# A change to a kernel

A Trainium2 kernel in raw Bass. Each change is traced through the code before it is run; then its result is given, and at the end why.

## The inputs

From the reference program:

~~~python
D_MODEL = 1024
BATCH = 1
SEQ = 512
DEPTH = 1
CHUNK = 64
Q_BLOCK = 128
HEAD_DIM = 64
N_HEADS_SB = 8
N_HEADS_FOX = 8
D_SB = N_HEADS_SB * HEAD_DIM
D_FOX = N_HEADS_FOX * HEAD_DIM
N_BRANCH = 2
IN_SIZES = (D_SB, D_SB, D_SB, D_SB,
            D_FOX, D_FOX, D_FOX, D_FOX,
            N_HEADS_FOX,
            N_BRANCH * D_MODEL)
D_IN = sum(IN_SIZES)
EPS = 1e-6
NEG_BIG = -1e30
QBLK = 128
MEM_LEN = 256
POOL_WIDTH = D_MODEL // 4
POOL_GROUPS = 4
POOL_GDIM = POOL_WIDTH // POOL_GROUPS
POOL_WINDOWS = (2, 4, 8, 16)
RWKV_WIDTH = D_MODEL // 4
RWKV_HEAD = 64
RWKV_HEADS = RWKV_WIDTH // RWKV_HEAD
D_DECAY_LORA = 64
D_AAA_LORA = 64
D_GATE_LORA = 128
RWKV_COLS = 3 * RWKV_WIDTH + D_DECAY_LORA + D_AAA_LORA + D_GATE_LORA
RWKV_SPLITS = tuple(int(i) for i in np.cumsum(
    [RWKV_WIDTH, RWKV_WIDTH, RWKV_WIDTH, D_DECAY_LORA, D_AAA_LORA]))
RWKV_GN_EPS = 64e-5
DIFF_WIDTH = D_MODEL // 2
DIFF_HEADS = 4
DIFF_VDIM = DIFF_WIDTH // DIFF_HEADS
XA_HEADS = 4
def setup_inputs(seed=0):
    out = dict(first_inputs(seed))
    for name, value in second_inputs(seed + 1).items():
        if name != "x":
            out[name + "_2"] = value
    return out
def setup_inputs(seed=0):
    import zlib
    import numpy as np
    out = dict(_drawn_inputs(seed))
    spreads = {}
    factors = {'norm_g': 5.339,
     'b_gate': 8.0,
     'mix_norm_g_2': 2.917,
     'pool_scale_2': 7.451,
     'rwkv_w2_2': 6.956,
     'rwkv_a0_2': 5.845,
     'rwkv_k_k_2': 6.152,
     'rwkv_k_a_2': 4.048,
     'rwkv_ln_w_2': 8.0,
     'rwkv_ln_b_2': 8.0,
     'diff_q_norm_2': 6.779,
     'diff_k_norm_2': 6.87,
     'diff_lk1_2': 4.647,
     'diff_lk2_2': 5.248,
     'diff_subln_2': 5.928,
     'xa_norm_g_2': 8.0,
     'mem_norm_g_2': 8.0,
     'xa_q_norm_2': 8.0,
     'xa_k_norm_2': 8.0,
     'ffn_norm_g_2': 12.575,
     'ffn_conv_b_2': 17.718}
    for name, (base, spread) in spreads.items():
        noise = np.random.default_rng([zlib.crc32(name.encode()), seed]).standard_normal(out[name].shape)
        drawn = base * np.exp(spread * noise) if base else spread * noise
        out[name] = __import__('jax').numpy.asarray(drawn.astype(out[name].dtype))
    for name, factor in factors.items():
        out[name] = (out[name] * factor).astype(out[name].dtype)
    return out
~~~

## The kernel

This version passes the check below. Parts that the changes do not touch are left out, as marked.

~~~python
from contextlib import ExitStack
import numpy as np
import concourse.bass as bass
from concourse import mybir
F32 = mybir.dt.float32
F32R = mybir.dt.float32r
BF16 = mybir.dt.bfloat16
ACT = mybir.ActivationFunctionType
ALU = mybir.AluOpType
P = 128
T = 512
D = 1024
KD = D // P
# ... lines 14 to 16 left out
FFN = 2816
KF = FFN // P
# ... lines 19 to 26 left out
SLOTS_A, SLOTS_B = 4, 3
XA_HEADS = 4
CHUNK = 64
NCH = T // CHUNK
POOL_WINDOWS = (2, 4, 8, 16)
PAD = 16
# ... lines 33 to 38 left out
RAW = 3
HI = 2
PIECES = 4
SIDE_PARTS = (0, 6, 12, 16)
CHUNK_F = KD * 256
ADA_RING = 4
ADA_COLS, GATE_COLS = 2 * D, D
ADA_AFTER = ((), (0,), (1,), (2, 3), (4,), (5, 6, 7), (), ())
EARLY_CHUNKS = 15
# ... lines 48 to 54 stand in the diff
               ("pool_scale", 2), ("mu", 8), ("w0", 2), ("a0", 2), ("k_k", 2), ("k_a", 2), ("r_k", 2),
               ("ln_w", 2), ("ln_b", 2), ("dq_g", 1), ("dk_g", 1), ("lq", 2), ("lk", 2), ("subln", 1),
               ("xa_g", 8), ("mem_g", 8), ("xq_g", 2), ("xk_g", 2), ("ffn_g", 8), ("conv_w", 66),
# ... lines 58 to 73 left out
def shape_constants():
# ... lines 75 to 102 left out
    put("restart", np.broadcast_to(tok % CHUNK != 0, (P, T)))
# ... lines 104 to 106 left out
    j = np.arange(T)[None, :] - (T - P)
    dist = -np.abs(t - j).astype(np.float64)
    seen = (j < 0) | (j // CHUNK <= t // CHUNK)
# ... lines 110 to 116 stand in the diff
            if name not in sems:
                sems[name] = ctx.enter_context(nc.semaphore(name))
            return sems[name]
        class Ring:
            def __init__(self, name, banks):
                self.filled = sem(f"{name}_filled")
                self.ids = {}
                self.use(banks)
            def use(self, banks):
                self.banks = banks
                self.turn = 0
            def take(self, pe, key):
                b = self.banks[self.turn % len(self.banks)]
                self.turn += 1
                if tiles[b]:
                    pe.wait_ge(moved[b], tiles[b])
                if b in second_of:
                    pe.wait_ge(moved[second_of[b][0]], second_of[b][1])
                    del second_of[b]
                tiles[b] += 1
                self.ids[key] = len(self.ids), b, tiles[b]
                return bank[b]
            def full(self, eng, key):
                eng.wait_ge(self.filled, self.ids[key][0] + 1)
                return bank[self.ids[key][1]]
            def out(self, key):
                return moved[self.ids[key][1]]
            def wait_out(self, eng, key):
                eng.wait_ge(moved[self.ids[key][1]], self.ids[key][2])
        class PairRing(Ring):
            def take(self, pe, key):
                b = self.banks[self.turn % len(self.banks)]
                self.turn += 1
                for i in range(2):
                    if tiles[b + i]:
                        pe.wait_ge(moved[b + i], tiles[b + i])
                tiles[b] += 1
                second_of[b + 1] = b, tiles[b]
                self.ids[key] = len(self.ids), b, tiles[b]
                return bank[b], bank[b + 1]
            def full(self, eng, key):
                eng.wait_ge(self.filled, self.ids[key][0] + 1)
                return two_banks[self.ids[key][1]]
# ... lines 160 to 168 left out
        def sb_both(name, *dims):
            with nc.sbuf_tensor(name, [P, int(np.prod(dims))], F32) as plain:
                pass
            return view(plain[:, :], dims), sb(name + "_low", *dims, kind=F32R)
        w_raw, w_lo = sb_both("weights", KD * F_WIDE + (RAW - 1) * CHUNK_F)
        w_hi = sb("weights_high", KD * F_WIDE + (HI - 1) * CHUNK_F, kind=F32R)
# ... lines 175 to 178 left out
        xres = sb("xres", KD, T)
# ... lines 180 to 190 left out
        with nc.sbuf_tensor("arena", [P, ARENA], F32) as arena:
            pass
        def at(a, *dims):
            n = int(np.prod(dims))
            assert a + n <= ARENA, (a, n)
            return view(arena[:, a:a + n], dims)
        def at_r(name, a, *dims):
            n = int(np.prod(dims))
            assert a + n <= ARENA, (a, n)
            with ExitStack() as held:
                if a:
                    held.enter_context(nc.sbuf_tensor(name + "_below", [P, a], F32))
                part = held.enter_context(nc.sbuf_tensor(name, [P, n], F32R))
            return view(part[:, :], dims)
# ... lines 205 to 227 left out
        qb, kb, vb = at(6144, 4, T), at(8192, 4, T), at(10240, 4, T)
# ... lines 229 to 272 left out
        DEC = (24, 48)
        RESTART = MIX_AT + 1024
        mix_raw = [at(RESTART, T)] + [at(9248 + 512 * m, T) for m in range(1, 4)]
        mix_lo = [v[:, m, :] for v in (at_r("mix_low_a", 5152, 4, T),) for m in range(4)] + \
            [at_r("mix_low_b", RESTART, T)] + [v[:, m, :] for v in (at_r("mix_low_c", 9760, 3, T),) for m in range(3)]
        mix_hi = [v[:, m, :] for v in (at_r("mix_high_a", 7200, 4, T),) for m in range(4)] + \
            [v[:, m, :] for v in (at_r("mix_high_b", V[1] + 2048, 3, T),) for m in range(3)] + [at_r("mix_high_c", 9248, T)]
        POOL_SPLITS, MIX_SPLITS, MIX_ORDER = (0, 1, 4, 5, 6), (2, 3, 7), (0, 1, 4, 5, 6, 2, 3, 7)
        kx, vx = at(5152, 8, MEM), at(0, 2, D)
        qx = at(17440, 8, T)
        ox_raw = [at(2048, 4, T), at(7200, 4, T)]
        ox_lo = [at_r("xa_low_a", 2048, 4, T), at_r("xa_low_b", 7200, 4, T)]
        ox_hi = at_r("xa_high", 11296, 8, T)
# ... lines 286 to 293 stand in the diff
        bank = [whole[b // 2][:, T * (b % 2):T * (b % 2 + 1)] for b in range(8)]
        moved = [sem(f"bank{b}_moved") for b in range(8)]
        tiles = [0] * 8
        second_of = {}
        M = Ring("main", [0, 1, 2, 3])
        F = Ring("side", [7])
# ... lines 300 to 303 left out
        TR = Ring("turn", [4, 5])
        PV = Ring("mix", [6, 7])
        NORM_RING = (M, M, PV, PV, PV, PV)
        SQ = ([bank[6], bank[7]], [bank[6], bank[7]]) + ([sq[:, 0, :], sq[:, 1, :]],) * 4
        rms_first, h_first = bank[6], [bank[7], bank[4]]
        loaded = [sem(f"weights{s}_loaded") for s in range(RAW)]
        used = [sem(f"weights{s}_used") for s in range(RAW)]
        chunk_end = []
# ... lines 312 to 318 stand in the diff
        def raw_of(c):
            return h_slots[0][c] if c < 2 else slot_of(w_raw, c % RAW, width_of(c))
        def lo_of(c):
            return h_slots[1][c] if c < 2 else slot_of(w_lo, c % RAW, width_of(c))
        def hi_of(c):
            return h_slots[2][c % 2] if c in (0, 1, 4, 5) else slot_of(w_hi, c % HI, width_of(c))
        def hi_holder(c):
# ... lines 326 to 331 stand in the diff
            return v.rearrange("q a c n -> q a (c n)")
        def half(v, i):
            return v[:, :, 256 * i:256 * (i + 1)]
# ... lines 335 to 345 left out
        def _(pe):
            free_slot = []
            def mm(o, lhsT, rhs, start, stop, signal=None, skip=False):
                ins = nc.tensor.matmul(o, lhsT, rhs, start=start, stop=stop, skip_group_check=skip)
                if signal is not None:
                    ins.then_inc(signal, 1)
                elif free_slot:
                    ins.then_inc(used[free_slot.pop()], 1)
            def turn(o, i, signal=None, rows=P):
                ins = nc.tensor.transpose(o, i, ident[0:rows, 0:rows])
                if signal is not None:
                    ins.then_inc(signal, 1)
            def next_chunk(k, cols):
                c = len(chunk_end)
                chunk_end.append(("used", c % RAW, c // RAW + 1))
                return c % RAW, [v[:, 0:k * cols].rearrange("p (k n) -> p k n", k=k) for v in (hi_of(c), lo_of(c))]
            def split_ready(k, nk):
                c, piece = len(chunk_end) - 1, -(-(k + 1) * PIECES // nk)
                if k == 0 or piece > -(-k * PIECES // nk):
                    pe.wait_ge(sem("weights_split"), PIECES * c + piece)
            def mm3(o, left, right, first, last, signal=None):
                mm(o, left[0], right[0], first, False)
                mm(o, left[0], right[1], False, False)
                mm(o, left[1], right[0], False, last, signal)
            chunk = [None]
            def project(key, tiles, nk, rhs, n, ready=None, cols=256, after=None, first=0):
                for m in range(first, first + tiles):
# ... lines 373 to 375 left out
                    slot, w = chunk[0]
# ... lines 377 to 390 left out
            def side_part(key, m, part):
                first, last = SIDE_PARTS[part], SIDE_PARTS[part + 1]
# ... lines 393 to 396 left out
                slot, w = chunk[0]
                for i in range(first, last):
                    if key == "vb":
                        half, k = divmod(i, KD)
# ... lines 401 to 413 left out
            def project_rows(key, first, last, lhs, blocks, wide=256):
                for i in range(first, last):
# ... lines 416 to 419 left out
                    slot, w = chunk[0]
# ... lines 421 to 542 left out
            def side(i):
                tile, part = divmod(i, 2)
                key, m = ("vb", tile) if tile < 4 else ("zb", tile - 4) if tile < 8 else ("g", tile - 8)
# ... lines 546 to 708 left out
            def twisted(o, col, lhs, rhs, outward, signal=None):
                for c in range(NB):
                    for hh, p in ((0, 0), (0, 1), (1, 1 - outward), (1, outward)):
                        near, far = slice(CHUNK * p, CHUNK * (p + 1)), slice(CHUNK * (p ^ hh), CHUNK * ((p ^ hh) + 1))
                        rows, cols = (near, far) if outward else (far, near)
# ... lines 714 to 815 left out
            def mixed_in(pair, first, last):
                if first == 0:
                    slot, w = next_chunk(KD, 256)
# ... lines 819 to 821 left out
                slot, hi, lo = mixed_banks[pair][0:3]
                for mi in range(2):
                    o, cols = mixed_banks[pair][3 + mi], slice(P * mi, P * (mi + 1))
# ... lines 825 to 894 left out
            for j in range(KF // 2):
                for half in range(2):
                    slot, w = next_chunk(KD, 256)
                    for mi in range(2):
                        o = M.take(pe, ("up", 2 * j + mi, half))
                        for k in range(KD):
                            if mi == 0:
                                split_ready(k, KD)
                            if j == 0 and half == 0 and mi == 0:
                                h_ready(3)(k)
                            mm3(o, [p_[:, k, P * mi:P * (mi + 1)] for p_ in w], h(k), k == 0, k == KD - 1,
                                M.filled if k == KD - 1 else None)
                        if j == 0 and half == 0 and mi == 0:
# ... lines 908 to 926 stand in the diff
            def link(ins):
                links[0] += 1
                ins.then_inc(sem("act_link"), 1)
                act.wait_ge(sem("act_link"), links[0])
            chunks = [0]
            def full(key):
                return (F if key in F.ids else M).full(act, key)
            def split_weights(part=0, parts=1):
# ... lines 935 to 941 stand in the diff
                if part == 0:
                    act.wait_ge(*loaded_of(c))
                    if hi_holder(c) is not None:
                        end = chunk_end[hi_holder(c)]
                        if end[0] == "used":
                            act.wait_ge(used[end[1]], end[2])
                        else:
# ... lines 949 to 954 stand in the diff
            def high(hi, raw, done):
                nc.scalar.activation(hi, raw, ACT.Copy).then_inc(done, 1)
            def squares(n, src, width, ready, after=None, tiles_=range(KD)):
# ... lines 958 to 968 left out
            def inverse_rms(n, width, to=rms):
# ... lines 970 to 974 left out
                nc.scalar.activation(to[:, 0:width], to[:, 0:width], ACT.Exp, scale=-0.5).then_inc(sem("rms_ready"), 1)
            def move(key, dst, src=None, ring_=M, scale=None):
                o = ring_.full(act, key)
                s_ = o if src is None else src(o)
                if scale is None:
                    nc.scalar.activation(dst, s_, ACT.Copy).then_inc(ring_.out(key), 1)
                elif isinstance(scale, float):
                    nc.scalar.activation(dst, s_, ACT.Copy, scale=scale).then_inc(ring_.out(key), 1)
# ... lines 983 to 1058 left out
            act.dma_start(vx_kept, vx0).then_inc(sem("keys_kept"), 16)
            for i, name in enumerate(("ident", "mask_strict", "mask_incl")):
                high(masks[:, i, :], con(name), sem("masks"))
# ... lines 1062 to 1075 left out
            def rows_out(key, dst, first=0, last=2 * NB):
                for i in range(first, last):
                    c, b = divmod(i, NB)
                    if c == 0:
                        o = M.full(act, (key, c, b))
                        nc.scalar.activation(f_cols[:, b, :], o[:, 256:F_WIDE], ACT.Copy).then_inc(sem("f_cols"), 1)
                        act.wait_ge(sem("f_cols"), b + 1)
                    move((key, c, b), dst[:, b, 256 * c:256 * (c + 1)], lambda o: o[:, 0:256])
                    if b == NB - 1:
                        split_weights()
            for m in range(4):
                move(("qa", m), qa[:, m, :], scale=HEAD ** -0.5)
                split_after(m)
            for _ in range(2):
# ... lines 1090 to 1095 stand in the diff
            act.wait_ge(sem("keys_kept"), 32)
            for m in range(4):
                silu("a", m)
# ... lines 1099 to 1106 left out
            M.wait_out(act, "f")
            link(nc.scalar.activation(fa, fx, ACT.Abs))
            link(nc.scalar.activation(fa, fa, ACT.Exp, scale=-1.0))
# ... lines 1110 to 1115 stand in the diff
                    c, half = divmod(m, 2)
                    move(("vb", m), vb[:, 2 * half:2 * half + 2, 256 * c:256 * (c + 1)],
                         lambda o: o.rearrange("p (b n) -> p b n", b=2), F)
                else:
                    move(("zb", m - 4), gated["b"][:, m - 4, :], None, F)
            def stick_step(i):
# ... lines 1122 to 1138 left out
                if i == 1:
                    act.wait_ge(sem("nF_ready"), 1)
                    act.dma_start(nF_kept, nF[0:HEADS, :]).then_inc(sem("nF_stored"), 16)
                if i == 4:
                    act.wait_ge(sem("nF_stored"), 16)
                    act.dma_start(nF_bc[0], nF_kept[0:2, :].partition_broadcast(P)).then_inc(sem("nF0_loaded"), 16)
# ... lines 1145 to 1162 left out
            def fox_step(i):
# ... lines 1164 to 1177 left out
                if i in (5, 9):
                    pair = i // 4 + 1
                    M2.wait_out(act, ("b", NB * (pair - 1) - 1))
                    act.dma_start(nF_bc[pair % 2], nF_kept[2 * pair:2 * pair + 2, :].partition_broadcast(P))\
                        .then_inc(sem(f"nF{pair % 2}_loaded"), 16)
# ... lines 1183 to 1190 left out
            for i in range(2 * N + LAG):
                if i < N + 2:
                    stick_step(i)
                if i == N + 1:
                    act.wait_ge(sem("silu"), 8)
                    act.dma_start(nF_bc[1], nF_kept[2:4, :].partition_broadcast(P)).then_inc(sem("nF1_loaded"), 16)
                if i >= N:
# ... lines 1198 to 1203 stand in the diff
            for _ in range(2):
                split_weights()
            for m in range(KD):
                act.wait_ge(sem("merged_raw"), m + 1)
                high(merged_hi[m], merged_raw[:, m, :], sem("merged_hi"))
                if m % 4 == 3:
                    split_weights()
            def between_blocks(k):
                act.wait_ge(sem("h_raw"), KD + k + 1)
                high(h_hi[:, k, :], h_raw[:, k, :], sem("h_hi"))
                split_after(k)
            squares(2, xres, T, lambda k: M.wait_out(act, ("wo", k)), between_blocks)
            act.dma_start(at(MIX_AT, DIFF_COL - MIX_COL), consts_in[:, MIX_COL:DIFF_COL]).then_inc(sem("mix_loaded"), 16)
            inverse_rms(2, T)
            squares(3, xres, T, lambda k: act.wait_ge(sem("x2_ready"), k + 1))
            act.dma_start(x2_kept, xres).then_inc(sem("x2_stored"), 16)
# ... lines 1220 to 1434 left out
            def memory_step(i):
# ... lines 1436 to 1447 left out
                if 0 <= n < N and n % NB == NB - 1:
                    PV.wait_out(act, ("yx", n))
                    for m in (2 * (n // NB), 2 * (n // NB) + 1):
                        high(ox_hi[:, m, :], ox_raw[m // 4][:, m % 4, :], sem("xa_hi"))
# ... lines 1452 to 1459 left out
            def before_ffn(k):
                act.wait_ge(sem("h_raw"), 3 * KD + k + 1)
                high(h_hi[:, k, :], h_raw[:, k, :], sem("h_hi"))
                split_after(k)
            squares(5, xres, T, lambda k: M.wait_out(act, ("xo", k)), before_ffn)
            inverse_rms(5, T)
            nc.scalar.preload_act_table_set("gelu_and_others")
            for j in range(KF // 2 + 1):
                if j:
                    split_weights()
                if j < KF // 2:
# ... lines 1471 to 1486 stand in the diff
            tt, ts, stt = nc.vector.tensor_tensor, nc.vector.tensor_scalar, nc.vector.scalar_tensor_tensor
            def link(ins):
                links[0] += 1
                ins.then_inc(sem("dve_link"), 1)
                dve.wait_ge(sem("dve_link"), links[0])
            def add_square(n, k, width):
# ... lines 1493 to 1495 left out
                if k == 0:
                    if n:
                        NORM_RING[n - 1].full(dve, ("norm", n - 1))
                    nc.vector.tensor_copy(acc[:, 0:width], s_).then_inc(sem("squares_added"), 1)
                else:
                    dve.wait_ge(sem("squares_added"), i)
                    tt(acc[:, 0:width], acc[:, 0:width], s_, ALU.add).then_inc(sem("squares_added"), 1)
            def low(lo, raw, hi, done):
                return tt(lo, raw, hi.bitcast(F32), ALU.subtract).then_inc(done, 1)
# ... lines 1505 to 1509 left out
            def low_h(n, k, lo, raw, hi):
                dve.wait_ge(sem("h_hi"), KD * n + k + 1)
                low(lo[:, k, :], raw[:, k, :], hi[:, k, :], sem("h_ready"))
# ... lines 1513 to 1518 left out
            for k in range(KD):
                dve.wait_ge(sem("memory_hi"), k + 1)
                stt(memn_lo[:, k, :], mem_raw[:, k, :], par("mem_g", k), memn_hi[:, k, :].bitcast(F32),
                    ALU.mult, ALU.subtract).then_inc(sem("memory_ready"), 1)
# ... lines 1523 to 1595 left out
            def stick_step(i):
# ... lines 1597 to 1605 left out
                if i < N:
# ... lines 1607 to 1611 left out
                    for hh in range(2):
                        v = w[:, hh, ::-1]
                        ins = nc.vector.tensor_tensor_scan(v, ones(end), v, 0.0, ALU.mult, ALU.add)
# ... lines 1615 to 1622 left out
            def fox_step(i):
# ... lines 1624 to 1628 left out
                if i < N:
# ... lines 1630 to 1638 left out
                    for hh in range(2):
                        c = 8 + 2 * (i % SLOTS_B) + hh
                        ins = nc.vector.tensor_tensor_reduce(pairs[:, i % SLOTS_B, hh, 0:end], o[:, hh, 0:end],
# ... lines 1642 to 1645 left out
                if 0 <= n < N:
# ... lines 1647 to 1650 left out
                    for hh in range(2):
                        w = pairs[:, n % SLOTS_B, hh, 0:end]
                        ins = ts(w, w, small[:, 48 + c + hh:49 + c + hh], None, ALU.mult)
# ... lines 1654 to 1676 left out
            def residual(key, n, extra=None, gate=None):
                for m in range(KD + 1):
                    if m < KD:
                        o = M.full(dve, (key, m))
                        if gate is not None:
                            ins = stt(xres[:, m, :], o, gate(m), xres[:, m, :], ALU.mult, ALU.add)
                        else:
                            ins = tt(xres[:, m, :], o, xres[:, m, :], ALU.add)
                        ins.then_inc(M.out((key, m)), 1)
                        if extra is not None:
                            extra(m)
                    if m >= 1 and n is not None:
                        add_square(n, m - 1, T)
                if extra is not None:
                    extra(KD)
# ... lines 1692 to 1752 left out
            for j in range(2):
# ... lines 1754 to 1763 left out
                for part in range(2):
# ... lines 1765 to 1767 left out
                    ins = tt(d, d, u[rows, PAD:], ALU.subtract)
# ... lines 1769 to 1795 left out
            def distances(i):
                if 0 <= i < N:
# ... lines 1798 to 1804 left out
                    for cp in range(2):
                        c = 8 + 2 * (i % 3) + cp
                        ins = nc.vector.tensor_tensor_reduce(dslot[i % 3][:, cp, 0:end], o[:, cp, 0:end],
# ... lines 1808 to 1881 left out
            for c in range(1, NCH - 1):
                o = C[1].full(dve, ("S", c))
                for j in range(2):
                    ins = stt(St[j][:, c + 1, :], o[:, j, 0:CHUNK], small[:, DEC[j] + c:DEC[j] + c + 1], H0[j][:, c, :],
                              ALU.mult, ALU.add)
                    ins.then_inc(C[1].out(("S", c)) if j else sem("state0"), 1)
# ... lines 1888 to 1939 left out
            def memory_step(i):
# ... lines 1941 to 1951 left out
                for n in (i - 5, i - 6):
                    if 0 <= n < N and n % NB == NB - 1:
                        m = 2 * (n // NB) + i - 5 - n
                        dve.wait_ge(sem("xa_hi"), m + 1)
                        low(ox_lo[m // 4][:, m % 4, :], ox_raw[m // 4][:, m % 4, :], ox_hi[:, m, :], sem("xa_split"))
# ... lines 1957 to 1967 left out
            def ffn_input(m):
                if m < KD:
                    M.wait_out(dve, ("xo", m))
                    ts(h_raw[:, m, :], xres[:, m, :], par("ffn_g", m), None, ALU.mult).then_inc(sem("h_raw"), 1)
# ... lines 1972 to 1976 left out
            for j in range(KF // 2 + 1):
                if j < KF // 2:
                    for mi in range(2):
                        m = 2 * j + mi
                        a, c = conv_in[:, m % 3, :], gact_raw[:, m, :]
                        if m >= 3:
                            dve.wait_ge(sem("conv"), m - 2)
                        o = M.full(dve, ("up", m, 0))
                        tt(a[:, 2:T + 2], o, rms[:, :], ALU.mult).then_inc(M.out(("up", m, 0)), 1)
                        M.wait_out(dve, ("up", m, 0))
                        link(ts(c, a[:, 0:T], par("conv_w", m), par("conv_b", m), ALU.mult, ALU.add))
                        link(stt(c, a[:, 1:T + 1], par("conv_w", KF + m), c, ALU.mult, ALU.add))
# ... lines 1989 to 1996 stand in the diff
                        dve.wait_ge(sem("gelu"), m + 1)
# ... lines 1998 to 2004 stand in the diff
                for c in range(first, last):
                    n = width_of(c) // PIECES
                    for i in range(PIECES):
                        cols = slice(n * i, n * (i + 1))
                        pool.wait_ge(sem("weights_hi"), PIECES * c + i + 1)
                        nc.gpsimd.tensor_tensor(lo_of(c)[:, cols], raw_of(c)[:, cols], hi_of(c)[:, cols].bitcast(F32),
# ... lines 2011 to 2017 stand in the diff
            for j in range(2):
                ins = nc.gpsimd.memset(pool_u[:, j, 0:PAD], 0.0)
            ins.then_inc(sem("pads_zero"), 1)
            core = chunk_end.index(("dq", 7)) + 4
            low_weights(mixers + HI, core)
# ... lines 2023 to 2031 left out
            for n, k in enumerate(POOL_SPLITS):
                if n == len(POOL_SPLITS) - 1:
                    low_weights(core, core + 1)
                pool.wait_ge(sem("mixers_hi"), n + 1)
                nc.gpsimd.tensor_tensor(mix_lo[k], ycat03[:, k, :] if k < 4 else mix_raw[k - 4], mix_hi[k].bitcast(F32),
                                        ALU.subtract).then_inc(sem("heads_split"), 1)
            up = chunk_end.index(("up", 1, 0))
            low_weights(core + 1, up + HI)
            pool.wait_ge(sem("h_raw"), 3 * KD + 1)
# ... lines 2041 to 2047 stand in the diff
            sp.dma_start(mem_raw, mem_in).then_inc(sem("mem_loaded"), 16)
            def chunk_in(c):
                if c >= 2 + RAW:
                    sp.wait_ge(used[c % RAW], c // RAW)
                sp.dma_start(raw_of(c), with_f_in if c == WITH_F else stream_in[c]).then_inc(loaded_of(c)[0], 16)
            def ada_in_(k):
                if k >= ADA_RING:
                    sp.wait_ge(sem("ada_used"), k - ADA_RING + 1)
                sp.dma_start(ada_w[:, k % ADA_RING, :], ada_in[k, :, 0:ADA_COLS])\
                    .then_inc(sem(f"ada{k % ADA_RING}_loaded"), 16)
            def gate_in(k):
                if k >= ADA_RING:
                    sp.wait_ge(sem("gate_used"), k - ADA_RING + 1)
                sp.dma_start(gate_w[:, k % ADA_RING, :], ada_in[k, :, ADA_COLS:])\
                    .then_inc(sem(f"gate{k % ADA_RING}_loaded"), 16)
            chunk_in(0)
            sp.dma_start(consts[:, :], consts_in[:, 0:MIX_COL]).then_inc(sem("consts_loaded"), 16)
# ... lines 2065 to 2072 left out
            sp.dma_start(xres[:, :, :], x_in).then_inc(sem("x_loaded"), 16)
# ... lines 2074 to 2088 left out
            sp.dma_start(params[:, LATE_PARAM:], params_in[:, LATE_PARAM:]).then_inc(sem("late_loaded"), 16)
            rounds = STREAM // RAW
            with sp.Fori(EARLY_CHUNKS // RAW, rounds) as i:
                for s in range(RAW):
                    sp.wait_ge(used[s], i)
                    sp.dma_start(slot_of(w_raw, s, CHUNK_F), stream_in[bass.ds(i * RAW + s, 1), :, :].rearrange("a p n -> p (a n)"))\
                        .then_inc(loaded[s], 16)
# ... lines 2096 to 2117 stand in the diff
def lay_params(a):
    out = np.zeros((P, NPARAM), np.float32)
    def put(name, value):
# ... lines 2121 to 2149 left out
def lay_stream(a):
    w_in, w_in2, up = (np.asarray(a[k])[0] for k in ("w_in", "w_in_2", "ffn_w_up_2"))
# ... lines 2152 to 2160 left out
    parts.append(lay_chunks(w_in2[:, 1280:], 256))
    for key in ("w_out_2", "xa_wq_2", "xa_wo_2"):
        parts.append(lay_chunks(np.asarray(a[key])[0], 256))
    halves = [lay_chunks(up[:, FFN * i:FFN * (i + 1)], 256) for i in range(2)]
    parts.append(np.stack(halves, 1).reshape(2 * halves[0].shape[0], P, -1))
    return np.ascontiguousarray(np.concatenate(parts, 0))
def lay_with_f(a):
    w_in = np.asarray(a["w_in"])[0]
# ... lines 2169 to 2175 stand in the diff
    a = {k: np.asarray(v) for k, v in inputs.items()}
    rows = lambda v: np.ascontiguousarray(v.T.reshape(KD, P, -1).transpose(1, 0, 2))
    arrays = {
# ... lines 2179 to 2182 left out
        "ada": np.ascontiguousarray(np.asarray(a["w_ada"])[0].reshape(KD, P, 3 * D)),
        "stream": lay_stream(a),
        "with_f": lay_with_f(a),
        "down": lay_down(a["ffn_w_down_2"][0]),
    }
    nc = _bacc.Bacc("TRN2", target_bir_lowering=False, num_devices=1)
    ins = [nc.dram_tensor("in_" + n, list(v.shape), F32, kind="ExternalInput").ap() for n, v in arrays.items()]
    out = nc.dram_tensor("out", [P, KD, T], F32, kind="ExternalOutput").ap()
    x2_kept = nc.dram_tensor("x2_kept", [P, KD, T], F32, kind="Internal").ap()
# ... lines 2192 to 2198 stand in the diff
~~~

## The check

Each version is built for the chip and then run in the instruction-level simulator with its race detector on. The run must end, and the outputs must be finite and agree with the reference within bounds. A version can fail by a data race, a semaphore race, a deadlock, NaN or inf, wrong values, a read of memory that it has not written, or a refusal by the build. The simulator fills memory that was never written with NaN and refuses most reads of bytes that still belong to an earlier tile.

## Change 1, to the kernel above

~~~diff
--- before.py
+++ after.py
@@ -48,7 +48,15 @@
 WITH_F, F_WIDE = 12, 256 + HEADS
 STREAM = 85
 DOWN_K = KF // 2
-DOWN = 2 * KD
+DOWN_N = T // 2
+DOWN_PAIRS = KD // 2
+DOWN_W = DOWN_K * P
+A11, A12, A21, A22 = range(4)
+S1, S2, S3, S4 = range(4)
+FORMS = 7
+DOWN = FORMS * DOWN_PAIRS
+DOWN_RAW, DOWN_HI = 5, 4
+GROUPS = ((0, 3), (3, 6), (6, 9), (9, 11))
 PARAM_COLS = {}
 _at = 0
 for _n, _c in (("c", 8), ("b_ada", 24), ("norm_g", 8), ("b_gate", 16), ("final_g", 8), ("mix_g", 8),
@@ -110,7 +118,7 @@
     put("dist", np.stack([np.where(seen, dist * 2.0 ** (-8.0 * (h + 1) / DIFF_HEADS), NEG)
                           for h in range(DIFF_HEADS)], 1))
     return out
-def build(nc, x_in, mem_in, params_in, consts_in, ada_in, stream_in, with_f_in, down_in, out, x2_kept, kx_kept, vx_kept, nF_kept):
+def build(nc, x_in, mem_in, params_in, consts_in, ada_in, stream_in, with_f_in, down_in, out, x2_kept, kx_kept, vx_kept, nF_kept, sums_kept):
     with ExitStack() as ctx:
         sems = {}
         def sem(name):
@@ -286,8 +294,17 @@
         W3 = 21536
         xneg, xexp, xpt = at(W3, 3, MEM), at(W3 + 768, 3, MEM), at(W3 + 1536, 3, MEM)
         xsq, xrinv = at(13344, 4, T), at(15392, 2, T)
-        gact_raw, gact_lo, gact_hi = at(0, KF, T), at_r("gact_low", 0, KF, T), \
-            at_r("gact_high", KF * T, KF, T)
+        gact_raw, gact_lo = at(0, KF, T), at_r("gact_low", 0, KF, T)
+        quad = KF * T // 4
+        t_raw = [at(KF * T + quad * i, DOWN_K, DOWN_N) for i in range(2)]
+        t_lo = [at_r(f"t{i}_low", KF * T + quad * i, DOWN_K, DOWN_N) for i in range(2)]
+        t_hi = [at_r(f"t{i}_high", KF * T + quad * (2 + i), DOWN_K, DOWN_N) for i in range(2)]
+        def quarter(v, half, side):
+            return v[:, DOWN_K * half:DOWN_K * (half + 1), DOWN_N * side:DOWN_N * (side + 1)]
+        q11, q12, q21, q22 = (quarter(gact_raw, i, n) for i in range(2) for n in range(2))
+        form_raw = [q11, t_raw[0], t_raw[1], q12, q21, q11, q22]
+        form_lo = [quarter(gact_lo, 0, 0), t_lo[0], t_lo[1], quarter(gact_lo, 0, 1), quarter(gact_lo, 1, 0),
+                   quarter(gact_lo, 0, 0), quarter(gact_lo, 1, 1)]
         conv_in = at(2 * KF * T, 3, T + 2)
         whole = [ctx.enter_context(nc.psum_tensor(f"banks{b}", [P, 2 * T], F32))[:, :] for b in range(0, 8, 2)]
         two_banks = {2 * i: v.rearrange("p (a b) -> p a b", a=2) for i, v in enumerate(whole)}
@@ -312,7 +329,7 @@
         flat = lambda v: v.rearrange("p a b -> p (a b)")
         h_slots = [[flat(v)[:, CHUNK_F * i:CHUNK_F * (i + 1)] for i in range(2)] for v in (h_raw, h_lo, h_hi)]
         def width_of(c):
-            return DOWN_K * P if c >= STREAM else KD * F_WIDE if c == WITH_F else CHUNK_F
+            return KD * F_WIDE if c == WITH_F else CHUNK_F
         def slot_of(v, i, n):
             a = i and KD * F_WIDE + (i - 1) * CHUNK_F
             return v[:, a:a + n]
@@ -326,6 +343,32 @@
             return c - HI if c >= 8 else c - 4 if c >= 4 else None
         def loaded_of(c):
             return (sem(f"first{c}_loaded"), 16) if c < 2 else (loaded[c % RAW], 16 * ((c - 2) // RAW + 1))
+        DOWN_SLOT = [(STREAM + i) % RAW for i in range(RAW)] + [3, 4]
+        DOWN_HI_SLOT = [(STREAM + i) % HI for i in range(HI)] + [2, 3]
+        FROM_POOL = tuple(i for i in range(DOWN) if i < DOWN_PAIRS or i % DOWN_PAIRS == 0)
+        def down_slot(i):
+            return DOWN_SLOT[i % DOWN_RAW]
+        def down_raw(i):
+            s = down_slot(i)
+            return slot_of(w_raw, s, DOWN_W) if s < RAW else h_slots[0][s - RAW][:, 0:DOWN_W]
+        def down_lo(i):
+            s = down_slot(i)
+            return slot_of(w_lo, s, DOWN_W) if s < RAW else h_slots[1][s - RAW][:, 0:DOWN_W]
+        def down_hi(i):
+            s = DOWN_HI_SLOT[i % DOWN_HI]
+            return slot_of(w_hi, s, DOWN_W) if s < HI else h_slots[2][s - HI][:, 0:DOWN_W]
+        def down_loaded(i):
+            s, turn = down_slot(i), i // DOWN_RAW
+            if s < RAW:
+                return loaded[s], 16 * ((STREAM + i % DOWN_RAW - 2) // RAW + 1 + turn)
+            return sem(f"first{s - RAW}_loaded"), 16 * (turn + 2)
+        def down_form(i):
+            return divmod(i, DOWN_PAIRS)
+        DOWN_BANKS = {0: (4, 5), 1: (6, 7), 2: (4, 5), 3: (0, 1), 4: (2, 3), 5: (0, 1), 6: (6, 7)}
+        DOWN_ONTO = {2: 0, 5: 3, 6: 1}
+        def down_bank(i):
+            f, p = down_form(i)
+            return bank[DOWN_BANKS[f][p // 2]][:, DOWN_N * (p % 2):DOWN_N * (p % 2 + 1)]
         block = ctx.enter_context(nc.Block())
         QUADS = ((0, 0), (1, 1), (0, 1), (1, 0))
         def flat2(v):
@@ -908,19 +951,31 @@
                             norm_sum(5, T)
                     free_slot.append(slot)
                     chunk_end[-1] = ("up", 2 * j + 1, half)
-            for m in range(KD):
-                o = M.take(pe, ("down", m))
-                for part in range(2):
-                    slot, w = next_chunk(DOWN_K, P)
-                    for k in range(DOWN_K):
-                        kf = DOWN_K * part + k
-                        split_ready(k, DOWN_K)
-                        if m == 0:
-                            pe.wait_ge(sem("gact_split"), kf + 1)
-                        mm3(o, [p_[:, k, :] for p_ in w], (gact_hi[:, kf, :], gact_lo[:, kf, :]),
-                            kf == 0, kf == KF - 1, M.filled if kf == KF - 1 else None)
-                    free_slot.append(slot)
-            assert len(chunk_end) == STREAM + DOWN
+            M.use([4, 5, 6, 7, 0, 1, 2, 3])
+            for i in range(DOWN):
+                f, p = down_form(i)
+                if f in DOWN_ONTO:
+                    pe.wait_ge(sem("down_moved"), DOWN_PAIRS * DOWN_ONTO[f] + p + 1)
+                elif p % 2 == 0:
+                    M.take(pe, ("down", f, p))
+                o = down_bank(i)
+                whi, wlo = (v(i).rearrange("p (k n) -> p k n", k=DOWN_K) for v in (down_hi, down_lo))
+                for k in range(DOWN_K):
+                    g = k // 3
+                    if i not in FROM_POOL and k == 0:
+                        pe.wait_ge(sem("down_low"), i + 1 - sum(j < i for j in FROM_POOL))
+                    elif i in FROM_POOL and k % 3 == 0:
+                        pe.wait_ge(sem("down_low_pool"), len(GROUPS) * FROM_POOL.index(i) + g + 1)
+                    if p == 0 and f < 2:
+                        pe.wait_ge(sem("forms_split"), DOWN_K * f + k + 1)
+                    elif p == 0 and k % 3 == 0:
+                        pe.wait_ge(sem("forms_split"), 2 * DOWN_K + len(GROUPS) * (f - 2) + g + 1)
+                    last = k == DOWN_K - 1
+                    right = t_hi[f % 2][:, k, :], form_lo[f][:, k, :]
+                    mm(o, whi[:, k, :], right[0], k == 0 and f not in DOWN_ONTO, False, skip=True)
+                    mm(o, whi[:, k, :], right[1], False, False, skip=True)
+                    mm(o, wlo[:, k, :], right[0], False, last, sem("down_done") if last else None, skip=True)
+            assert len(chunk_end) == STREAM
         @block.scalar
         def _(act):
             links = [0]
@@ -935,7 +990,8 @@
                 c = chunks[0]
                 if part == parts - 1:
                     chunks[0] += 1
-                if c >= len(chunk_end):
+                if c >= STREAM:
+                    down_high(c - STREAM)
                     return
                 n = width_of(c) // parts
                 cols = slice(n * part, n * (part + 1))
@@ -949,6 +1005,13 @@
                             full(end)
                 nc.scalar.activation(hi_of(c)[:, cols], raw_of(c)[:, cols], ACT.Copy)\
                     .then_inc(sem("weights_hi"), PIECES // parts)
+            def down_high(i):
+                act.wait_ge(*down_loaded(i))
+                if i < DOWN_HI:
+                    full(("up", KF - 1, int(i > 0)))
+                else:
+                    act.wait_ge(sem("down_done"), i - DOWN_HI + 1)
+                nc.scalar.activation(down_hi(i), down_raw(i), ACT.Copy).then_inc(sem("down_hi"), 1)
             def split_after(m):
                 if m % 2 == 1:
                     split_weights()
@@ -1090,6 +1153,8 @@
                 split_weights()
             act.wait_ge(sem("kx_ready"), 8)
             act.dma_start(kx_kept, kx0).then_inc(sem("keys_kept"), 16)
+            for to in (S1, S3):
+                act.dma_start(sums_kept[to], down_in[A21]).then_inc(sem("sums_copied"), 16)
             rows_out("va", va)
             o = TR.full(act, "gate")
             nc.scalar.activation(gate_rows, o, ACT.Copy).then_inc(TR.out("gate"), 1)
@@ -1110,6 +1175,8 @@
             nc.scalar.activation(fa, fa, ACT.Ln, bias=1.0).then_inc(sem("f_ln"), 1)
             for _ in range(2):
                 split_weights()
+            act.wait_ge(sem("sums_added"), 2 * 16 * DOWN_PAIRS)
+            act.dma_start(sums_kept[S2], sums_kept[S1]).then_inc(sem("sums_copied"), 16)
             N = PAIRS * NB
             def side_out(m):
                 if m < 4:
@@ -1198,6 +1265,8 @@
                     fox_step(i - N)
             for m in range(4):
                 gated_high(4 + m)
+            act.wait_ge(sem("sums_added"), 3 * 16 * DOWN_PAIRS)
+            act.dma_start(sums_kept[S4], sums_kept[S2]).then_inc(sem("sums_copied"), 16)
             for m in range(SIDE_G, 16):
                 gate_out(m)
                 gate_inverse(m)
@@ -1471,16 +1540,26 @@
                     split_weights()
                 if j:
                     for m in (2 * j - 2, 2 * j - 1):
-                        M.wait_out(act, ("up", m, 1))
-                        high(gact_hi[:, m, :], gact_raw[:, m, :], sem("gact_hi"))
+                        if m < DOWN_K:
+                            M.wait_out(act, ("up", m, 1))
+                        else:
+                            act.wait_ge(sem("forms_made"), m - DOWN_K + 1)
+                        f, k = divmod(m, DOWN_K)
+                        high(t_hi[f][:, k, :], form_raw[f][:, k, :], sem("forms_hi"))
                 if j < KF // 2:
                     for mi in range(2):
                         m = 2 * j + mi
                         act.wait_ge(sem("conv"), m + 1)
                         nc.scalar.activation(gact_raw[:, m, :], gact_raw[:, m, :], ACT.Gelu).then_inc(sem("gelu"), 1)
-            for _ in range(DOWN):
-                split_weights()
-            assert chunks[0] == STREAM + DOWN + HI
+            assert chunks[0] == STREAM + HI
+            for i in range(HI, DOWN):
+                down_high(i)
+                f, p = down_form(i + 1)
+                if p == 0 and 2 <= f < FORMS:
+                    act.wait_ge(sem("down_done"), DOWN_PAIRS * (f - 1))
+                    for g, (first, last) in enumerate(GROUPS):
+                        act.wait_ge(sem("forms_made"), 3 * DOWN_K + (g + 1 if f == 5 else 0))
+                        high(t_hi[f % 2][:, first:last, :], form_raw[f][:, first:last, :], sem("forms_hi"))
         @block.vector
         def _(dve):
             links = [0]
@@ -1989,8 +2068,17 @@
                         stt(c, a[:, 2:T + 2], par("conv_w", 2 * KF + m), c, ALU.mult, ALU.add).then_inc(sem("conv"), 1)
                 if j:
                     for m in (2 * j - 2, 2 * j - 1):
-                        dve.wait_ge(sem("gact_hi"), m + 1)
-                        low(gact_lo[:, m, :], gact_raw[:, m, :], gact_hi[:, m, :], sem("gact_split"))
+                        M.wait_out(dve, ("up", m, 1))
+                        f, k = divmod(m, DOWN_K)
+                        if f == 0:
+                            tt(t_raw[0][:, k, :], q11[:, k, :], q12[:, k, :], ALU.subtract).then_inc(sem("forms_made"), 1)
+                        else:
+                            dve.wait_ge(sem("forms_made"), k + 1)
+                            tt(q12[:, k, :], q12[:, k, :], q22[:, k, :], ALU.subtract).then_inc(sem("forms_made"), 1)
+                            stt(t_raw[1][:, k, :], q22[:, k, :], -1.0, t_raw[0][:, k, :], ALU.mult, ALU.subtract)\
+                                .then_inc(sem("forms_made"), 1)
+                        dve.wait_ge(sem("forms_hi"), m + 1)
+                        low(form_lo[f][:, k, :], form_raw[f][:, k, :], t_hi[f][:, k, :], sem("forms_split"))
                 if j < KF // 2:
                     for mi in range(2):
                         m = 2 * j + mi
@@ -1998,7 +2086,51 @@
                         link(tt(gact_raw[:, m, :], gact_raw[:, m, :], rms[:, :], ALU.mult))
                         o = M.full(dve, ("up", m, 1))
                         tt(gact_raw[:, m, :], o, gact_raw[:, m, :], ALU.mult).then_inc(M.out(("up", m, 1)), 1)
-            residual("down", None)
+            def tile_of(p, half, first=0, last=T):
+                return xres[:, 2 * p + half, first:last]
+            def to_output(v, o, op):
+                return tt(v, v, o, op)
+            def down_out(i):
+                f, p = down_form(i)
+                dve.wait_ge(sem("down_done"), i + 1)
+                if f:
+                    dve.wait_ge(sem("down_moved"), i - DOWN_PAIRS + 1)
+                else:
+                    M.wait_out(dve, ("xo", KD - 1))
+                o = down_bank(i)
+                c11, c12 = tile_of(p, 0, 0, DOWN_N), tile_of(p, 0, DOWN_N, T)
+                c21, c22 = tile_of(p, 1, 0, DOWN_N), tile_of(p, 1, DOWN_N, T)
+                if f == 2:
+                    to_output(c12, o, ALU.add)
+                    both = tile_of(p, 1).rearrange("q (a n) -> q a n", a=2)
+                    ins = to_output(both, o.unsqueeze(1).broadcast_to([P, 2, DOWN_N]), ALU.subtract)
+                else:
+                    c, op = {0: (c11, ALU.add), 1: (c22, ALU.subtract), 3: (c22, ALU.add), 4: (c11, ALU.add),
+                             5: (c21, ALU.add), 6: (c12, ALU.add)}[f]
+                    ins = to_output(c, o, op)
+                ins.then_inc(sem("down_moved"), 1)
+            def down_low(i):
+                if i < DOWN and i not in FROM_POOL:
+                    dve.wait_ge(sem("down_hi"), i + 1)
+                    low(down_lo(i), down_raw(i), down_hi(i), sem("down_low"))
+            for i in range(DOWN):
+                f, g = down_form(i + DOWN_PAIRS)
+                if i:
+                    down_out(i - 1)
+                down_low(i + 3)
+                if 2 <= f < FORMS:
+                    first, last = GROUPS[g]
+                    if f == 2:
+                        dve.wait_ge(sem("down_done"), DOWN_PAIRS)
+                        dve.wait_ge(sem("forms_made"), 3 * DOWN_K)
+                        tt(q11[:, first:last, :], q21[:, first:last, :], t_raw[1][:, first:last, :], ALU.add)\
+                            .then_inc(sem("forms_made"), 1)
+                    if f == 5:
+                        dve.wait_ge(sem("forms_made"), 3 * DOWN_K + g + 1)
+                    dve.wait_ge(sem("forms_hi"), 2 * DOWN_K + len(GROUPS) * (f - 2) + g + 1)
+                    low(form_lo[f][:, first:last, :], form_raw[f][:, first:last, :], t_hi[f % 2][:, first:last, :],
+                        sem("forms_split"))
+            down_out(DOWN - 1)
         @block.gpsimd
         def _(pool):
             def low_weights(first, last):
@@ -2011,7 +2143,20 @@
                                                 ALU.subtract).then_inc(sem("weights_split"), 1)
             nc.gpsimd.memset(small[:, 63:64], 0.0).then_inc(sem("fills"), 1)
             mixers = chunk_end.index(("zr", 1))
-            low_weights(0, mixers + HI)
+            def add(to, what, copied):
+                pool.wait_ge(sem("sums_copied"), 16 * copied)
+                for p in range(DOWN_PAIRS):
+                    pool.dma_start(sums_kept[to, p], down_in[what, p], accum_op=ALU.add, max_dma_last_dim=4 * DOWN_W).then_inc(sem("sums_added"), 16)
+            vb, go = chunk_end.index(("vb", 1)), chunk_end.index(("oa", 3)) + 3
+            low_weights(0, vb - 4)
+            add(S1, A22, 2)
+            low_weights(vb - 4, vb - 2)
+            add(S3, A11, 2)
+            low_weights(vb - 2, vb + 3)
+            add(S2, A11, 3)
+            low_weights(vb + 3, go)
+            add(S4, A12, 4)
+            low_weights(go, mixers + HI)
             pool.wait_ge(sem("x2_ready"), 1)
             for s in range(3):
                 nc.gpsimd.memset(zraw[:, s, 0:1], 0.0)
@@ -2041,7 +2186,13 @@
             for s in range(3):
                 ins = nc.gpsimd.memset(conv_in[:, s, 0:2], 0.0)
             ins.then_inc(sem("conv_zero"), 1)
-            low_weights(up + HI, STREAM + DOWN)
+            low_weights(up + HI, STREAM)
+            for i in FROM_POOL:
+                pool.wait_ge(sem("down_hi"), i + 1)
+                for first, last in GROUPS:
+                    cols = slice(P * first, P * last)
+                    nc.gpsimd.tensor_tensor(down_lo(i)[:, cols], down_raw(i)[:, cols], down_hi(i)[:, cols].bitcast(F32),
+                                            ALU.subtract).then_inc(sem("down_low_pool"), 1)
         @block.sync
         def _(sp):
             sp.dma_start(params[:, 0:LATE_PARAM], params_in[:, 0:LATE_PARAM]).then_inc(sem("params_loaded"), 16)
@@ -2096,22 +2247,23 @@
             for c in range(rounds * RAW, STREAM):
                 sp.wait_ge(used[c % RAW], c // RAW)
                 sp.dma_start(raw_of(c), stream_in[c]).then_inc(loaded[c % RAW], 16)
-            width = DOWN_K * P
-            rounds = DOWN // RAW
-            with sp.Fori(0, rounds) as i:
-                for s in range(RAW):
-                    slot = (STREAM + s) % RAW
-                    sp.wait_ge(used[slot], i + (STREAM + s) // RAW)
-                    sp.dma_start(slot_of(w_raw, slot, width),
-                                 down_in[bass.ds(i * RAW + s, 1), :, :].rearrange("a p n -> p (a n)"))\
-                        .then_inc(loaded[slot], 16)
-            for c in range(rounds * RAW, DOWN):
-                slot = (STREAM + c) % RAW
-                sp.wait_ge(used[slot], (STREAM + c) // RAW)
-                sp.dma_start(slot_of(w_raw, slot, width), down_in[c]).then_inc(loaded[slot], 16)
-            for m in range(KD):
-                M.wait_out(sp, ("down", m))
-                sp.dma_start(out[:, m, :], xres[:, m, :]).then_inc(sem("stored"), 16)
+            down_from = [down_in[A11], sums_kept[S1], sums_kept[S2], sums_kept[S3], down_in[A12], down_in[A22], sums_kept[S4]]
+            for i in range(DOWN):
+                f, p = down_form(i)
+                if i < RAW:
+                    sp.wait_ge(used[down_slot(i)], (STREAM + i) // RAW)
+                elif i < DOWN_RAW:
+                    sp.wait_ge(used[(STREAM - 1) % RAW], (STREAM - 1) // RAW + 1)
+                else:
+                    sp.wait_ge(sem("down_done"), i - DOWN_RAW + 1)
+                if i == DOWN_PAIRS:
+                    sp.wait_ge(sem("sums_added"), 4 * 16 * DOWN_PAIRS)
+                sp.dma_start(down_raw(i), down_from[f][p]).then_inc(down_loaded(i)[0], 16)
+            for f, half in ((5, 1), (6, 0)):
+                for p in range(DOWN_PAIRS):
+                    m = 2 * p + half
+                    sp.wait_ge(sem("down_moved"), DOWN_PAIRS * f + p + 1)
+                    sp.dma_start(out[:, m, :], xres[:, m, :]).then_inc(sem("stored"), 16)
             sp.wait_ge(sem("stored"), 16 * KD)
 def columns(v, n):
     return np.asarray(v, np.float32).reshape(n, P).T
@@ -2169,7 +2321,7 @@
     return lay_chunks(np.concatenate([w_in[:, 1024:1280], w_in[:, 4096:4096 + HEADS]], 1), F_WIDE)[0]
 def lay_down(w):
     return np.ascontiguousarray(
-        w.reshape(2, DOWN_K, P, KD, P).transpose(3, 0, 2, 1, 4).reshape(DOWN, P, DOWN_K * P))
+        w.reshape(2, DOWN_K, P, DOWN_PAIRS, 2, P).transpose(4, 0, 3, 2, 1, 5).reshape(4, DOWN_PAIRS, P, DOWN_W))
 def kernel(**inputs):
     from concourse import bacc as _bacc
     from concourse.bass_utils import run_bass_kernel_spmd as _run
@@ -2192,7 +2344,8 @@
     kx_kept = nc.dram_tensor("kx_kept", [P, KD, MEM], F32, kind="Internal").ap()
     vx_kept = nc.dram_tensor("vx_kept", [P, 2, D], F32, kind="Internal").ap()
     nF_kept = nc.dram_tensor("nF_kept", [HEADS, T], F32, kind="Internal").ap()
-    build(nc, *ins, out, x2_kept, kx_kept, vx_kept, nF_kept)
+    sums_kept = nc.dram_tensor("sums_kept", [4, DOWN_PAIRS, P, DOWN_W], F32, kind="Internal").ap()
+    build(nc, *ins, out, x2_kept, kx_kept, vx_kept, nF_kept, sums_kept)
     r = _run(nc, [{"in_" + n: v for n, v in arrays.items()}], core_ids=[0])
     got = r.results[0]["out"]
     return np.ascontiguousarray(got.transpose(1, 0, 2).reshape(D, T).T)[None]
~~~

### Trace

1. Hunks in order.
- Constants: DOWN becomes 7 × 4 = 28 weight tiles of 11 × 128 columns. Names for A11..A22 and S1..S4, and GROUPS, are added.
- Signature: `sums_kept` in DRAM.
- Arena: `gact_hi` goes. `t_raw`, `t_lo`, `t_hi` and the quarters q11..q22 come.
- Helpers: five raw/low slots, four high slots, `DOWN_BANKS`, `DOWN_ONTO`, `down_bank`.
- PE: a 28-tile loop using `down_done`, `down_moved`, `down_low`, `down_low_pool`, `forms_split`.
- ACT: `down_high`, three sets of DRAM copies, and highs of the forms.
- DVE: form making, lows, `down_out`.
- Pool: accumulating DMAs into `sums_kept` and lows for FROM_POOL.
- SP: loads for 28 tiles and eight stores. Then `lay_down` and the call.

2. Space. The quarter size is 22·512/4 = 2816 = 11·256 floats. t_raw0 and t_raw1 sit at 11264 and 14080, t_hi at 16896 and 19712, ending at 22528 = 2·KF·T, where `conv_in` begins. This is exactly the old `gact_hi` range, so the footprint does not grow. DOWN_W = 1408 fits a 2048-wide slot and an h slot.

3. Layout of A. `transpose(4, 0, 3, 2, 1, 5)` gives (row half, K half, pair, P, k, 128), reshaped to index 2·row + K half. So A11=0, A12=1, A21=2 and A22=3, with output tile m = 2p + half, matching `tile_of`.

4. Is the algebra right? S1=A21+A22, S3=A21+A11, S2=S1+A11, S4=S2+A12. The right-hand forms are B11; B11−B12; −B22−B11+B12; B12−B22; B21; B21+B12−B11−B22; B22. The products are P0..P6.
C12 takes P0+P2 and P1+P6: the A11 terms give B11+B12−B11−B22+B22 = B12, and A12 gives B22. C21 takes −(P0+P2)+(P3+P5): A21 gives B11, A22 gives B21, and A11 cancels. C22 takes −P1−(P0+P2)+P3: A21 gives B12, A22 gives B22. C11 takes P0+P4. The algebra holds, provided the accumulators really contain P0+P2, P3+P5 and P1+P6.

5. Do the accumulators contain those sums? `DOWN_ONTO = {2: 0, 5: 3, 6: 1}` keeps a finished product in PSUM, and the later form adds to it. Each bank holds two pairs: `bank[DOWN_BANKS[f][p // 2]][:, DOWN_N * (p % 2):...]`, with 256 columns each. The start flag is `k == 0 and f not in DOWN_ONTO`, with no term in p.
- i=0 (f=0, p=0): start on bank 4; its bits clear, then columns 0:256 are written and their bits set.
- i=1 (f=0, p=1): start again on bank 4, columns 256:512. The Trainium skill's page on PSUM states that such a matmul clears the written bits of the whole 2 KiB bank in the quadrants it writes, while leaving the data. Columns 0:256 keep P0 but lose their bits; columns 256:512 get bits.
- i=2, 3 do the same in bank 5.
- i=8 (f=2, p=0): start False at k=0. The bits on columns 0:256 are clear, so the first matmul overwrites P0. The remaining 32 matmuls accumulate, and the region ends as P2.
- i=9 (p=1): its bits are set, so it ends as P0+P2.
No matmul between i=1 and i=8 touches bank 4, since f=1 uses banks 6 and 7. Vector reads do not alter bits. So pairs 0 and 2 lose P0 in c12, c21 and c22.

6. The other two reuses. f=3 writes banks 0 and 1 (i=12..15), with starts on p=0 and p=1. f=4 uses banks 2 and 3. f=5 p=0 (i=20) finds clear bits in bank 0 and overwrites P3. f=6 p=0 (i=24) finds clear bits in bank 6, cleared by i=5, and overwrites P1. The even pairs lose all three carried products, terms of the full size of the result. `skip=True` leaves the flags unchanged, so it closes nothing.

7. Do Vector and PE meet in one bank? `down_out(0)` waits `down_done` ≥ 1 and reads bank 4, columns 0:256, while PE goes on to i=1 in columns 256:512 of bank 4. The odd pair has no `take`. The bytes are disjoint, but the bank and quadrants are the same, which the skill's PSUM page calls a collision on hardware. The check counts a PSUM bank conflict as a race, so this may be reported if the detector works per bank. By bytes, f=2 waits `down_moved` ≥ p+1, which orders the overlap.

8. Bank entry. `M.use([4,...])` and takes for f=0, p=0 and 2 give banks 4, 5; f=1 gives 6, 7; f=3 gives 0, 1; f=4 gives 2, 3. They agree with DOWN_BANKS, and `take` waits for the earlier tiles moved out of those banks.

9. Weight slots. FROM_POOL is 0,1,2,3,4,8,12,16,20,24. For i=5, SP waits `down_done` ≥ 1, ACT waits ≥ 2, DVE forms low 5 at loop i=2 after `down_out(1)`, and PE waits `down_low` ≥ 6−5 = 1. At i=27, PE waits 28−10 = 18, the total of DVE tiles. No cycle shows here.

10. Forms. For f=2, ACT at i=7 waits `down_done` ≥ 4 before rewriting t_hi[0]. DVE makes q11 from t_raw[1] before the in-place low of the same group, and after `down_done` ≥ 4. `forms_made` totals 11+22 = 33 = 3·DOWN_K before that, then 37. `forms_split` reaches 22+4(f−1) after form f, as PE expects.

11. DRAM sums. S1 and S3 are copied (32), then added (64 each). ACT waits 128 before S2←S1, Pool waits 48, ACT waits 192 before S4←S2, Pool waits 64, and SP waits 256 before i=4. Each read of a sum follows full completion counts. The chunk indices deciding the Pool/ACT interleaving stand partly in omitted lines.

12. Stores. f=5 finishes the odd tiles (c22 was done at f=3) and f=6 the even ones; eight stores make 128 on `stored`.

13. Weighing. The lost products in steps 5 and 6 occur on every schedule and give finite, large errors in the even pairs. The shared-bank access in step 7 is the rival and would come first if detected per bank; bytes stay disjoint and ordered. The forecast is finite but wrong output values.

Verdict before the run: it gives wrong values (chance of passing: 7 in 100).

### Result

The version failed with a data race.

~~~text
PsumBankConflict: PSUM bank conflict (core 0): DVE READ(banks4) and the earlier PE WRITE(banks4) both use PSUM bank 4, partitions 0-31, and nothing orders them: the earlier instruction is PE instruction #6228 and engine DVE is only synchronized with PE instructions through #6210.
Prior Instruction I-7555 :  PE Matmult out=[dt.float32@banks4_set+256:[[1024, 128], [1, 256]]] in=[dt.float32r@t0_high_set+1280:[[2816, 128], [1, 256]], dt.float32r@weights_low_set+4800:[[6208, 128], [1, 128]]] start_tensor_calc=False stop_tensor_calc=False tile_size=(128, 128) tile_position=(0, 0) 
Current Instruction I-12259 : DVE TensorTensor wait:S[bank3_moved]>=45 out=[dt.float32@xres_set:[[4096, 128], [1, 256]]] in=[dt.float32@xres_set:[[4096, 128], [1, 256]], dt.float32@banks4_set:[[1024, 128], [1, 256]]] op=AluOpType.add  update:S[down_moved]++1
~~~

## Trying a fix

Step 7 found it: I-12259, waiting only for its own tile, reads columns 0:256 of banks4; I-7555 (#6228, k=5, offset +256) is tile 1, after #6210. Both sides now wait by bank. Step 5's second start is mended too, likewise for steps 6's reuses.

~~~diff
--- before.py
+++ after.py
@@ -956,5 +956,5 @@
                 f, p = down_form(i)
                 if f in DOWN_ONTO:
-                    pe.wait_ge(sem("down_moved"), DOWN_PAIRS * DOWN_ONTO[f] + p + 1)
+                    pe.wait_ge(sem("down_moved"), DOWN_PAIRS * DOWN_ONTO[f] + (p | 1) + 1)
                 elif p % 2 == 0:
                     M.take(pe, ("down", f, p))
@@ -973,5 +973,5 @@
                     last = k == DOWN_K - 1
                     right = t_hi[f % 2][:, k, :], form_lo[f][:, k, :]
-                    mm(o, whi[:, k, :], right[0], k == 0 and f not in DOWN_ONTO, False, skip=True)
+                    mm(o, whi[:, k, :], right[0], k == 0 and p % 2 == 0 and f not in DOWN_ONTO, False, skip=True)
                     mm(o, whi[:, k, :], right[1], False, False, skip=True)
                     mm(o, wlo[:, k, :], right[0], False, last, sem("down_done") if last else None, skip=True)
@@ -2093,5 +2093,5 @@
             def down_out(i):
                 f, p = down_form(i)
-                dve.wait_ge(sem("down_done"), i + 1)
+                dve.wait_ge(sem("down_done"), (i | 1) + 1)
                 if f:
                     dve.wait_ge(sem("down_moved"), i - DOWN_PAIRS + 1)
~~~

Vector reads a bank only after both its tiles are done, and a reuse waits until both are moved. The odd tile finds its bits cleared by the even start and overwrites. The new risk is a cycle, but a tile i+1 whose low weights Vector makes gets them three loop turns before Vector waits for it, tiles 1 and 3 get theirs from Pool, and the last count is 28. A later hidden fault in rounding or slots remains possible; passing looks likely. Chance of passing: 86 in 100.

The patched version passed the check.

The passed check confirms that the conflict is gone and no second fault stopped the run; it was not run on a chip. The patch cures the fault, giving up Vector's even read during the odd tile of that bank. The start hunk was never tested alone, so no run proves its need; it rests on the code and the PSUM page, as in step 5. "waiting only for its own tile" is false: `down_out(0)` also waits `M.wait_out(dve, ("xo", KD - 1))`.

## Why change 1 failed

The deciding rule, in the check and in the skill's PSUM page, goes by bank and quadrant, so disjoint columns do not help. Before the change, `M.take` gave each `("down", m)` a whole bank, and PE wrote it again only after Vector had moved it out. A chip would be harmed too wherever the accesses overlap: the page measured collisions at disjoint columns, with wrong reads.

The trace in hindsight. Step 7 found the pair of accesses; step 13 then demoted it: "bytes stay disjoint and ordered". That was the unchecked assumption. The bytes are disjoint, but nothing orders the read with the i=1 write, and step 7 had itself said that the check counts a PSUM bank conflict as a race. The conflict arises at the first product, before the first onto-form (i=8), and long before outputs are compared, so it had to rank first.

Steps 5 and 6 describe a second fault. Printed code and the PSUM page support it, but no run carried it to an output: the failing version stopped earlier, and the patched version starts a group only at even p, so the odd tile overwrites on bits already clear and the even tile's bits stay set for the onto-form. The recounts in steps 4, 9 and 10 hold.

To carry over. When a change packs two matmul outputs into column halves of one PSUM bank on the same partitions, check that each Vector or Scalar access to one half is ordered with PE's writes to the other, and that no start in one half clears the bits a later accumulation in the other needs.
